# A change to a kernel

A Trainium2 kernel in raw Bass. Each change is traced through the code before it is run; then its result is given, and at the end why.

## The inputs

From the reference program:

~~~python
D_MODEL = 1024
BATCH = 1
SEQ = 256
DEPTH = 4
N_MIXERS = 3
N_FOX_LAYERS = (DEPTH + 2) // 3
N_HGRN_LAYERS = (DEPTH + 1) // 3
N_CONV_LAYERS = DEPTH // 3
FOX_HEADS = 16
FOX_HEAD_DIM = D_MODEL // FOX_HEADS
FOX_BLOCK = 128
FOX_IN_WIDTH = 3 * D_MODEL + FOX_HEADS
FORGET_BIAS_INIT = 1.0
HGRN_EXPAND = 128
HGRN_HEADS = D_MODEL // HGRN_EXPAND
HGRN_KEY_DIM = HGRN_EXPAND
HGRN_VAL_DIM = D_MODEL // HGRN_HEADS
HGRN_KEY_WIDTH = HGRN_HEADS * HGRN_KEY_DIM
HGRN_VAL_WIDTH = HGRN_HEADS * HGRN_VAL_DIM
HGRN_IN_WIDTH = 2 * HGRN_KEY_WIDTH + 2 * HGRN_VAL_WIDTH
HGRN_CHUNK = 64
CONV_WIDTH = 3
N_GROUPS = 4
EXPERTS_PER_GROUP = 8
N_EXPERTS = N_GROUPS * EXPERTS_PER_GROUP
TOP_K = 2
EXPERT_DIM = 256
DEEPNORM_ALPHA = (2 * DEPTH) ** 0.25
DEEPNORM_BETA = (8 * DEPTH) ** -0.25
LN_EPS = 1e-5
RMS_EPS = 1e-6
kernel_name = 'hybrid_fox_hgrn2_shortconv_hmoe_deepnorm'
_drawn_inputs = setup_inputs
def setup_inputs(seed: int = 0) -> dict:
    key = jax.random.key(seed)
    ks = jax.random.split(key, 22)
    d = D_MODEL
    return {
        'x': _normal(ks[0], (BATCH, SEQ, d), 1.0),
        'ln_mix_g': 1.0 + _normal(ks[1], (DEPTH, d), 0.02),
        'ln_mix_b': _normal(ks[2], (DEPTH, d), 0.02),
        'ln_ffn_g': 1.0 + _normal(ks[3], (DEPTH, d), 0.02),
        'ln_ffn_b': _normal(ks[4], (DEPTH, d), 0.02),
        'fox_w_in': _normal(ks[5], (N_FOX_LAYERS, d, FOX_IN_WIDTH), d ** -0.5),
        'fox_b_f': FORGET_BIAS_INIT + _normal(ks[6], (N_FOX_LAYERS, FOX_HEADS), 0.1),
        'fox_w_out': _normal(ks[7], (N_FOX_LAYERS, d, d), d ** -0.5 * DEEPNORM_BETA),
        'hgrn_w_in': _normal(ks[8], (N_HGRN_LAYERS, d, HGRN_IN_WIDTH), d ** -0.5),
        'hgrn_lb_logits': _normal(ks[9], (DEPTH, HGRN_KEY_WIDTH), 0.1),
        'hgrn_norm_g': 1.0 + _normal(ks[10], (N_HGRN_LAYERS, HGRN_VAL_DIM), 0.02),
        'hgrn_w_out': _normal(ks[11], (N_HGRN_LAYERS, HGRN_VAL_WIDTH, d), HGRN_VAL_WIDTH ** -0.5 * DEEPNORM_BETA),
        'conv_w_in': _normal(ks[12], (N_CONV_LAYERS, d, 3 * d), d ** -0.5),
        'conv_w': _normal(ks[13], (N_CONV_LAYERS, CONV_WIDTH, d), CONV_WIDTH ** -0.5),
        'conv_w_out': _normal(ks[14], (N_CONV_LAYERS, d, d), d ** -0.5 * DEEPNORM_BETA),
        'moe_w_group': _normal(ks[15], (DEPTH, d, N_GROUPS), d ** -0.5),
        'moe_b_group': _normal(ks[16], (DEPTH, N_GROUPS), 0.01),
        'moe_w_expert': _normal(ks[17], (DEPTH, d, N_EXPERTS), d ** -0.5),
        'moe_b_expert': _normal(ks[18], (DEPTH, N_EXPERTS), 0.01),
        'moe_w_gate': _normal(ks[19], (DEPTH, N_EXPERTS, d, EXPERT_DIM), d ** -0.5),
        'moe_w_up': _normal(ks[20], (DEPTH, N_EXPERTS, d, EXPERT_DIM), d ** -0.5),
        'moe_w_down': _normal(ks[21], (DEPTH, N_EXPERTS, EXPERT_DIM, d), EXPERT_DIM ** -0.5 * DEEPNORM_BETA),
    }
def setup_inputs(seed=0):
    import zlib
    import numpy as np
    out = dict(_drawn_inputs(seed))
    spreads = {}
    factors = {'fox_b_f': 3.877,
     'hgrn_lb_logits': 6.402,
     'hgrn_norm_g': 7.12,
     'moe_b_group': 8.0,
     'moe_b_expert': 8.0}
    for name, (base, spread) in spreads.items():
        noise = np.random.default_rng([zlib.crc32(name.encode()), seed]).standard_normal(out[name].shape)
        drawn = base * np.exp(spread * noise) if base else spread * noise
        out[name] = __import__('jax').numpy.asarray(drawn.astype(out[name].dtype))
    for name, factor in factors.items():
        out[name] = (out[name] * factor).astype(out[name].dtype)
    return out
~~~

## The kernel

This version passes the check below. Parts that the changes do not touch are left out, as marked.

~~~python
import math
from contextlib import ExitStack
import numpy as np
import concourse.bass as bass
from concourse import mybir
F32 = mybir.dt.float32
I32 = mybir.dt.int32
ACT = mybir.ActivationFunctionType
ALU = mybir.AluOpType
AX = mybir.AxisListType.X
P = 128
D = 1024
KD = D // P
T = 256
TC = T // P
DEPTH = 4
HEADS, HD = 16, 64
# ... lines 18 to 20 left out
NE = NG * EG
ED = 256
FC = ED // P
HB = 512
NH = D // HB
LN_EPS, RMS_EPS = 1e-5, 1e-6
ALPHA = float((2 * DEPTH) ** 0.25)
BIG = 1e30
QE = 4
W = P // QE
NQ = NE // QE
NW = T // W
GU = 4
QU = GU + FC
UNIT = 4096
RING = 6
EARLY = 3
SLOTS = RING + EARLY
# ... lines 39 to 48 left out
MOE_AT = [MIX_AT[l] + MIX_UNITS[KINDS[l]] for l in range(DEPTH)]
PACKED = MOE_AT[-1] + NQ * QU
def slot_plan():
    at, nth, held = {}, {}, [0] * SLOTS
# ... lines 53 to 56 left out
        at[unit], nth[unit] = slot, held[slot]
# ... lines 58 to 66 left out
SLOT_OF, NTH = slot_plan()
# ... lines 68 to 70 left out
NM = NL - DIRECT
def constants():
    i, j = np.arange(P)[:, None], np.arange(P)[None, :]
    parts = {
        "tri": i <= j, "ones": np.ones((P, P)), "strict": i < j,
# ... lines 76 to 81 stand in the diff
    for m in LEVELS:
        block_i, block_j = i // (2 * m), j // (2 * m)
        mid = block_j * 2 * m + m
# ... lines 85 to 91 left out
    at, n = {}, 0
    for name, a in parts.items():
        at[name] = (n, n + a.shape[1])
        n += a.shape[1]
    return np.concatenate([np.asarray(a, np.float32) for a in parts.values()], 1), at
CONST, CONST_AT = constants()
EARLY_AT = 6160
# ... lines 99 to 101 left out
        self.no, self.bank, self.drainer, self.count = {}, {}, {}, {}
        self.of = {"A": 0, "V": 0}
        self.user, self.before = {}, {}
    def add(self, key, bank, drainer):
        self.no[key] = len(self.no) + 1
        self.bank[key], self.drainer[key] = bank, drainer
        self.of[drainer] += 1
        self.count[key] = self.of[drainer]
        self.before[key] = self.user.get(bank)
        self.user[bank] = key
    def mark(self, name, banks):
        self.before[name] = [self.user[b] for b in banks if b in self.user]
def plan():
    f = Fills()
    turn = [0]
    def rot(n, base=0):
        turn[0] += 1
        return base + turn[0] % n
# ... lines 120 to 126 stand in the diff
        if kind == 0:
            for name, drainer in (("q", "A"), ("k", "V")):
                for m in range(4):
                    f.add((name, l, m), rot(8), drainer)
# ... lines 131 to 187 left out
FILLS = plan()
def build(nc, a, out):
    with ExitStack() as ctx:
        def sb(name, shape, dt=F32):
            return ctx.enter_context(nc.sbuf_tensor(name, shape, dt))
        def sem(name):
            return ctx.enter_context(nc.semaphore(name))
# ... lines 195 to 201 stand in the diff
        small = sb("small", [P, 512])
        w_router = sb("w_router", [P, KD, NG + NE])
        b_router = sb("b_router", [P, DEPTH, NG + NE])
        taps = sb("taps", [P, CW, KD])
        most = sb("most", [P, DEPTH], I32)
        psum = ctx.enter_context(nc.psum_tensor("psum", [P, 8, HB], F32))
# ... lines 208 to 213 stand in the diff
        def region(t, at, shape):
            n = int(np.prod(shape))
            v = t[:, at:at + n]
            if len(shape) == 1:
                return v
            names = "abcd"[:len(shape)]
            spec = f"p ({' '.join(names)}) -> p {' '.join(names)}"
            return v.rearrange(spec, **{k: s for k, s in zip(names[:-1], shape[:-1])})
# ... lines 222 to 231 left out
        sm = region(extra, 0, [3, 384])
        pT = region(extra, 1152, [2, 384])
# ... lines 234 to 239 stand in the diff
        i_sb = region(work, 6144, [TC, D])
        sg_sb = region(work, 8192, [TC, D])
# ... lines 242 to 255 left out
        xw = region(work, 0, [2, KD, P])
# ... lines 257 to 262 left out
        stats = region(small, 0, [TC, 2, 6])
        mv = region(small, 24, [TC, 2])
        ve = region(small, 28, [TC])
# ... lines 266 to 271 stand in the diff
        vm4 = region(small, 130, [TC, NG])
        vm = region(small, 146, [TC])
# ... lines 274 to 293 left out
        le = region(work, 5440, [TC, NE])
        ranks = region(work, 5504, [TC, NE])
# ... lines 296 to 308 stand in the diff
        lfz_ready, lfe_ready, lf_ready = sem("lfz_ready"), sem("lfe_ready"), sem("lf_ready")
        nmax_ready, p_ready = sem("nmax_ready"), sem("p_ready")
        fg_ready, log_ready = sem("fg_ready"), sem("log_ready")
        lbx_ready, lbe_ready, diag_ready = sem("lbx_ready"), sem("lbe_ready"), sem("diag_ready")
        sg_ready, qd_ready, kd_ready, sc_ready, ssq_ready, on_ready = (
            sem(n) for n in ("sg_ready", "qd_ready", "kd_ready", "sc_ready", "ssq_ready", "on_ready"))
# ... lines 315 to 318 left out
        MOE = ("sel_ready", "gathered", "xw_ready", "silu_ready", "h_ready", "hT_filled", "hT_ready",
               "y0_ready", "y1_ready", "sel_made")
        first = {n: sem(f"{n}_1") for n in MOE}
        more = {n: sem(f"{n}_n") for n in MOE + ("combined", "shifted")}
# ... lines 323 to 327 left out
        def filled(key):
            return bank_filled, FILLS.no[key]
        def drained(key):
            return drained_by[FILLS.drainer[key]], FILLS.count[key]
        def bank(key, n=HB, at=0):
            return psum[:, FILLS.bank[key], at:at + n]
# ... lines 334 to 338 left out
        def moe_used(l, v):
            return unit_used, NQ * QU * l + v + 1
# ... lines 341 to 356 left out
        def _(sp):
# ... lines 358 to 406 left out
            for c in range(TC):
                sp.dma_start(x[:, c, :], a["x"][0, c * P:(c + 1) * P, :]).then_inc(x_in[c], 16)
            runs = 0
            for l in range(DEPTH):
                mixer(l)
                experts(l)
# ... lines 413 to 419 stand in the diff
        def _(pool):
            def small_loads():
                pool.dma_start(lb_in_sb, a["hgrn_lb_logits"].rearrange("r (p k) -> p r k", k=KD)).then_inc(lb_in, 16)
                pool.dma_start(b_router[:, :, 0:NG], a["moe_b_group"].partition_broadcast(P)).then_inc(b_in, 16)
                pool.dma_start(b_router[:, :, NG:], a["moe_b_expert"].partition_broadcast(P)).then_inc(b_in, 16)
                pool.dma_start(norm_g, a["hgrn_norm_g"][0].partition_broadcast(P)).then_inc(norm_in, 16)
# ... lines 426 to 450 stand in the diff
                    nc.gpsimd.memset(ka[64:66, :, :], 1.0).then_inc(ones_set, 1)
                    pool.wait_ge(ones_set, 2 * (j + 1))
                    pool.wait_ge(*drained(("cum", l)))
                    pool.dma_start(qa[65:66, :, :], cum[0:HEADS, 0:1, :]).then_inc(cum_in, 16)
                    pool.dma_start(ka[64:65, :, :], cum[0:HEADS, 1:2, :]).then_inc(cum_in, 16)
                elif kind == 1:
                    for h in range(HH):
                        pool.wait_ge(*drained(("E", l, h, TC - 1, 1)))
# ... lines 459 to 461 left out
                            nc.gpsimd.tensor_tensor(e, e, k, ALU.mult)
                        e = qk[:, h % 2, 0, NL - 1, :]
# ... lines 464 to 470 stand in the diff
                pe.sem_inc(s, FREE)
            pe.wait_ge(const_in, 16)
            def free(key):
                before = FILLS.before[key]
                for b in before if isinstance(before, list) else [before] if before else []:
                    pe.wait_ge(*drained(b))
            def keep_busy(n, bank_no):
                for _ in range(n):
                    nc.tensor.matmul(psum[:, bank_no, :], ident, const[:, 0:HB], start=True, stop=True)
            def transposes(key, parts):
                free(key)
                for i, t in enumerate(parts):
                    last = nc.tensor.transpose(bank(key, P, i * P), t, ident)
                last.then_inc(bank_filled, 1)
            def x_transposes(j, chunks=range(TC)):
                for c in chunks:
                    if j < 0:
# ... lines 488 to 498 stand in the diff
                for m in range(2):
                    key = (name, l, m0 + m)
                    free(key)
                    for s in range(2):
# ... lines 503 to 508 stand in the diff
            def tokens_unit(l, n, name, h):
                pe.wait_ge(*landed("mix", l, n))
                w = slot("mix", l, n).rearrange("p (k c) -> p k c", k=KD)
                for c in range(TC):
# ... lines 513 to 526 stand in the diff
                    pe.wait_ge(*landed("mix", l, n))
                    w = slot("mix", l, n).rearrange("p (k c) -> p k c", k=KD)
                    for c in range(TC):
                        for k in range(KD):
                            last = nc.tensor.matmul(psum[:, 4 + NH * c + h, :], lhs[:, k, c * P:(c + 1) * P], w[:, k, :],
                                                    start=False, stop=(k == KD - 1), skip_group_check=True)
                        if h == NH - 1:
                            last.then_inc(z_ready, 1)
                    if h == 0:
                        last.then_inc(half_ready, 1)
# ... lines 537 to 542 left out
            def attention(l, j):
# ... lines 544 to 548 left out
                for c in range(TC):
                    for k in range(KD):
                        last = nc.tensor.matmul(bank(key, HEADS, c * HEADS), xT[:, k, c * P:(c + 1) * P], wf[:, k, :],
# ... lines 552 to 569 left out
                for h in range(HEADS + 3):
# ... lines 571 to 576 left out
                    if 2 <= h < HEADS + 2:
# ... lines 578 to 581 left out
                        for i in range(3):
                            last = nc.tensor.transpose(bank(key, P, i * P), sm[:, g % 3, i * P:(i + 1) * P], ident)
                        last.then_inc(bank_filled, 1)
                    if h >= 3:
# ... lines 586 to 592 left out
                        nc.tensor.matmul(bank(key, P, P), pT[:, g % 2, T:3 * P], v_sb[:, 1, pair],
                                         start=False, stop=True).then_inc(bank_filled, 1)
                o_transposes(l, lambda c: drained(("O", l, HEADS - 1)))
                free(("z banks", l))
# ... lines 597 to 603 stand in the diff
                for h in range(NH):
                    for s, name in enumerate(("lb", "omlb")):
                        free((name, l, h))
                        nc.tensor.matmul(bank((name, l, h)), ones, flat[:, s, h * HB:(h + 1) * HB],
                                         start=True, stop=True).then_inc(bank_filled, 1)
# ... lines 609 to 624 left out
                for h in range(HH + 2):
# ... lines 626 to 637 left out
                    if 1 <= h <= HH:
# ... lines 639 to 645 left out
                        for c in range(TC):
# ... lines 647 to 651 left out
                            for i, m in enumerate(LEVELS[:DIRECT]):
                                for b in range(P // (2 * m)):
                                    at = 2 * m * b
                                    last = nc.tensor.matmul(psum[at:at + m, FILLS.bank[key], at + m:at + 2 * m],
# ... lines 656 to 661 left out
                        for c in range(TC):
                            last = nc.tensor.matmul(bank(key, P, c * P), kT[:, g, c * P:(c + 1) * P],
                                                    qT[:, g, c * P:(c + 1) * P], start=True, stop=True)
                        last.then_inc(bank_filled, 1)
                    if h >= 2:
# ... lines 667 to 674 left out
                        nc.tensor.matmul(bank(key, P, P), scT[:, g % 2, 1, :], ih[1],
                                         start=False, stop=True).then_inc(bank_filled, 1)
                o_transposes(l, lambda c: (on_ready, c + 1))
                free(("z banks", l))
# ... lines 679 to 685 stand in the diff
                        weights_unit(l, 2 * i + m, name, 2 * m)
                free(("z banks", l))
# ... lines 688 to 690 left out
            def gather(sems, n, par, half, to=1):
                pe.wait_ge(sems["sel_made"], n + 1)
                if to == 1:
                    pe.wait_ge(sems["xw_ready"], n * 2 + (half + FREE))
                for i in range(4):
                    for c in range(TC):
                        xk = x[:, c, (4 * half + i) * P:(4 * half + i + 1) * P]
                        last = nc.tensor.matmul(psum[:, to, i * P:(i + 1) * P], xk, sel[:, par, c, :],
                                                start=(c == 0), stop=(c == TC - 1))
                last.then_inc(sems["gathered"], 1)
            def quad(sems, n, par, slots, ahead, last_quad):
# ... lines 702 to 704 left out
                        pe.wait_ge(sems["xw_ready"], n * 2 + (2 + FREE))
                        keep_busy(2, 1)
                    if u % (GU // 2) == 0:
                        pe.wait_ge(sems["xw_ready"], n * 2 + (u // (GU // 2) + 1 + FREE))
# ... lines 709 to 753 left out
                if last_quad:
# ... lines 755 to 757 left out
                    last = combine(1)
                else:
                    for h in range(NH):
                        down(h)
                        last = combine(h)
# ... lines 763 to 770 left out
            def experts_more(l, runs):
                with pe.Fori(0, NW - 1) as w:
                    with pe.Fori(0, NQ) as q:
                        n = runs * MORE + w * NQ + q
                        gather(more, n, 0, 0)
                        gather(more, n, 0, 1)
                        quad(more, n, 0, [(ring[:, u, :], (more_in[u], n * 16 + 16)) for u in range(QU)], False, True)
# ... lines 778 to 784 stand in the diff
                    hgrn(l)
                else:
                    convolution(l)
# ... lines 788 to 804 stand in the diff
                pe.wait_ge(picked_ready, l + 1)
                nc.tensor.matmul(bank(key, NE), strict, picked[:, 0, :], start=True, stop=True)
# ... lines 807 to 809 left out
                nc.tensor.matmul(bank(key, NE, 2 * NE), ones, picked[:, 1, :], start=False, stop=True).then_inc(bank_filled, 1)
                keep_busy(2, FILLS.bank["logits", l])
                free(("moe banks", l))
                experts(l)
# ... lines 814 to 824 stand in the diff
            def step(ins):
                steps[0] += 1
                ins.then_inc(act_step, 1)
                act.wait_ge(act_step, steps[0])
# ... lines 829 to 852 stand in the diff
                step(nc.scalar.activation(lf_t, lf_t, ACT.Exp, scale=-1.0))
                nc.scalar.preload_act_table_set("natural_log")
                nc.scalar.activation(lf_t, lf_t, ACT.Ln, bias=1.0).then_inc(lfe_ready, 1)
                nc.scalar.preload_act_table_set("natural_log_exp_and_others")
                for m in range(4):
                    key = ("q", l, m)
                    act.wait_ge(*filled(key))
                    for s in range(2):
                        ins = nc.scalar.activation(qa[0:HD, 4 * m + s:4 * m + s + 3:2, :],
# ... lines 862 to 882 left out
            def hgrn(l):
# ... lines 884 to 904 left out
                for h in range(HH + 2):
# ... lines 906 to 913 left out
                    if h >= 2:
# ... lines 915 to 917 left out
                        for c in range(TC):
                            ins = nc.scalar.activation(square[:, c, :], bank(("pv", l, g), P, c * P), ACT.Square,
                                                       accum_out=ssq[:, c, g:g + 1])
                        ins.then_inc(ssq_ready, 1)
                inverse_roots(ssq, ssq_t, rms, ssqe_ready, 1, rms_seed)
                o_drains(l)
            def convolution(l):
                act.wait_ge(pad_set, 1)
# ... lines 926 to 958 stand in the diff
            nc.scalar.preload_act_table_set("natural_log_exp_and_others")
# ... lines 960 to 962 left out
            act.dma_start(const[:, 0:tables], a["const"][:, 0:tables]).then_inc(tables_in, 16)
# ... lines 964 to 982 left out
        def _(dve):
            v = nc.vector
            steps = [0]
            def step(ins):
                steps[0] += 1
                ins.then_inc(dve_step, 1)
                dve.wait_ge(dve_step, steps[0])
# ... lines 990 to 1003 stand in the diff
                step(v.tensor_tensor(tmp, tmp, val, ALU.mult))
# ... lines 1005 to 1033 stand in the diff
                dve.wait_ge(*filled(key))
                v.tensor_tensor(lf_z, bank(key, TC * HEADS).rearrange("p (c h) -> p c h", c=TC),
                                bf.unsqueeze(1).to_broadcast([P, TC, HEADS]), ALU.add).then_inc(drained_by["V"], 1)
                dve.wait_ge(*drained(key))
# ... lines 1038 to 1041 left out
                for m in range(4):
                    key = ("k", l, m)
                    dve.wait_ge(*filled(key))
                    for s in range(2):
                        ins = v.tensor_copy(ka[0:HD, 4 * m + s:4 * m + s + 3:2, :],
# ... lines 1047 to 1052 left out
                v.tensor_scalar(cum[0:HEADS, 1, :], c16, -1.0, None, ALU.mult).then_inc(drained_by["V"], 1)
# ... lines 1054 to 1062 left out
                        v.tensor_tensor(s, causal, bank(key, 3 * P), ALU.subtract).then_inc(drained_by["V"], 1)
# ... lines 1064 to 1240 left out
            def quad(sems, n, ahead):
                if ahead:
                    ahead()
                dve.wait_ge(sems["silu_ready"], n + 1)
                v.tensor_tensor(h_sb, silu_g, psum[:, 0, ED:2 * ED], ALU.mult).then_inc(sems["h_ready"], 1)
                dve.wait_ge(sems["hT_filled"], n + (1 + FREE))
                v.tensor_copy(hT, psum[:, 3, :].rearrange("p (i s) -> p i s", i=FC + TC)).then_inc(sems["hT_ready"], 1)
                dve.wait_ge(sems["unit_used"], n * QU + (GU + 1 + spare(sems)))
                v.tensor_copy(y_sb[:, 0:HB], psum[:, 2, :]).then_inc(sems["y0_ready"], 1)
# ... lines 1250 to 1259 left out
            def experts_more(l, runs):
                dve.wait_ge(z_ready, TC * (2 * l + 2))
                with dve.Fori(0, NW - 1) as w:
                    v.tensor_scalar(rank, rank, float(-W), None, ALU.add).then_inc(more["shifted"], 1)
                    with dve.Fori(0, NQ) as q:
                        n = runs * MORE + w * NQ + q
                        dve.wait_ge(more["shifted"], runs * (NW - 1) + w + 1)
                        dve.wait_ge(more["combined"], n + FREE)
                        select(more, n, q * QE, 0)
                        quad(more, n, None)
            for sems in (first, more):
# ... lines 1271 to 1276 stand in the diff
                    attention(l, KINDS[:l].count(0))
                elif KINDS[l] == 1:
# ... lines 1279 to 1285 left out
                runs = more_path(dve, l, runs, experts_more)
                dve.wait_ge(more["combined"], runs * MORE + FREE)
# ... lines 1288 to 1294 stand in the diff
    w_in = {0: inputs["fox_w_in"], 1: inputs["hgrn_w_in"], 2: inputs["conv_w_in"]}
    w_out = {0: inputs["fox_w_out"], 1: inputs["hgrn_w_out"], 2: inputs["conv_w_out"]}
    for l in range(DEPTH):
# ... lines 1298 to 1307 left out
        moe = units[MOE_AT[l]:MOE_AT[l] + NQ * QU].reshape(NQ, QU, P, UNIT)
        both = moe[:, :GU].reshape(NQ, GU, P, 2, QE, KD // GU, ED)
        for t, name in enumerate(("moe_w_gate", "moe_w_up")):
            both[:, :, :, t] = inputs[name][l].reshape(NQ, QE, GU, KD // GU, P, ED).transpose(0, 2, 4, 1, 3, 5)
# ... lines 1312 to 1323 stand in the diff
    out = nc.dram_tensor("out", (1, T, D), F32, kind="ExternalOutput").ap()
    build(nc, aps, out)
    r = run_bass_kernel_spmd(nc, [{f"in_{n}": v for n, v in arrays.items()}], core_ids=[0])
    return r.results[0]["out"]
~~~

## The check

Each version is built for the chip and then run in the instruction-level simulator with its race detector on. The run must end, and the outputs must be finite and agree with the reference within bounds. A version can fail by a data race, a semaphore race, a deadlock, NaN or inf, wrong values, a read of memory that it has not written, or a refusal by the build. The simulator fills memory that was never written with NaN and refuses most reads of bytes that still belong to an earlier tile.

## Change 1, to the kernel above

~~~diff
--- before.py
+++ after.py
@@ -76,6 +76,7 @@
         "alpha": np.eye(P) * ALPHA,
         "causal": np.concatenate([(j > i) * BIG, np.zeros((P, P)), (j > i) * BIG], 1),
         "iota": np.broadcast_to(np.arange(W) + 1, (P, W)),
+        "eps": np.full((P, 1), LN_EPS),
         "rev": np.broadcast_to(EG - np.arange(EG), (P, EG)),
     }
     spans, masks = [], []
@@ -120,7 +121,7 @@
     def transposed_x(j):
         for c in range(TC):
             for half in range(2):
-                f.add(("xT", j, c, half), rot(4), "V" if (c, half) == (1, 1) else "A")
+                f.add(("xT", j, c, half), rot(4), "AV"[c])
     transposed_x(-1)
     for l in range(DEPTH):
         kind = KINDS[l]
@@ -195,7 +196,7 @@
         ring = sb("ring", [P, RING, UNIT])
         x = sb("x", [P, TC, D])
         xT = sb("xT", [P, KD, T])
-        affine = sb("affine", [P, 2, D])
+        affine_t = sb("affine_t", [P, 2 * DEPTH, 2, KD])
         const = sb("const", [P, CONST.shape[1]])
         work = sb("work", [P, EARLY_AT + EARLY * UNIT])
         extra = work[:, O_AT + TC * D:]
@@ -208,6 +209,7 @@
         def table(name):
             return const[:, CONST_AT[name][0]:CONST_AT[name][1]]
         ident, ones, tri, strict = (table(n) for n in ("ident", "ones", "tri", "strict"))
+        ln_eps = table("eps")
         alpha_i, causal, iota, rev = (table(n) for n in ("alpha", "causal", "iota", "rev"))
         spans = table("spans")
         masks = const[:, CONST_AT["masks"][0]:CONST_AT["ident"][1]]
@@ -234,6 +236,8 @@
         psums = region(extra, 1920, [HEADS, TC])
         nmax = region(extra, 1952, [3, TC])
         rsum = region(extra, 1958, [2, TC])
+        oT = region(work, 0, [KD, T])
+        affine = region(work, EARLY_AT, [2, D])
         qT = region(work, 0, [HH, T])
         kT = region(work, 2048, [HH, T])
         fg = region(work, 4096, [TC, D])
@@ -266,6 +270,7 @@
         lnv = region(small, 30, [TC])
         rstd = region(small, 32, [TC])
         nt = region(small, 34, [TC])
+        nmr = region(small, 36, [TC])
         lg = region(small, 40, [TC, NG + NE])
         gm = region(small, 112, [TC])
         eq = region(small, 114, [TC, EG])
@@ -296,13 +301,14 @@
         const_in, b_in, w_r_in, wf_in, taps_in, lb_in, cum_in, norm_in = (
             sem(n) for n in ("const_in", "b_in", "w_r_in", "wf_in", "taps_in", "lb_in", "cum_in", "norm_in"))
         x_in = [sem(f"x_in{c}") for c in range(TC)]
-        affine_in, tables_in = sem("affine_in"), sem("tables_in")
+        affine_in, last_in, tables_in = sem("affine_in"), sem("last_in"), sem("tables_in")
         unit_in = [sem(f"unit_in{s}") for s in range(SLOTS)]
         part_in, half_in = [sem(f"part_in{s}") for s in range(1, PARTS)], sem("half_in")
         unit_used, half_ready = sem("unit_used"), sem("half_ready")
         bank_filled = sem("bank_filled")
         drained_by = {"A": sem("drained_act"), "V": sem("drained_dve")}
-        x_ready, z_ready = sem("x_ready"), sem("z_ready")
+        x_ready, z_ready = [sem(f"x_ready{c}") for c in range(TC)], sem("z_ready")
+        nmr_ready, last_ready = sem("nmr_ready"), sem("last_ready")
         var_ready, seed_ready = sem("var_ready"), sem("seed_ready")
         ones_set = sem("ones_set")
         dve_step, act_step = sem("dve_step"), sem("act_step")
@@ -413,7 +419,7 @@
                 runs = more_path(sp, l, runs, experts_more)
                 sp.wait_ge(more["unit_used"], runs * (MORE * QU) + FREE)
             for c in range(TC):
-                sp.wait_ge(x_ready, 2 * (TC * (2 * DEPTH - 1) + c + 1))
+                sp.wait_ge(last_ready, 2 * (c + 1))
                 sp.dma_start(out[0, c * P:(c + 1) * P, :], x[:, c, :]).then_inc(out_written, 16)
             sp.wait_ge(out_written, 16 * TC)
         @block.gpsimd
@@ -426,25 +432,28 @@
                 for w in range(CW):
                     pool.dma_start(taps[:, w, :], a["conv_w"][0, w].rearrange("(k p) -> p k", p=P),
                                    allow_slow_non_contiguous=True).then_inc(taps_in, 16)
-            def load_affine(j):
-                l, names = j // 2, (("ln_mix_g", "ln_mix_b"), ("ln_ffn_g", "ln_ffn_b"))[j % 2]
-                if j:
-                    pool.wait_ge(x_ready, 2 * TC * j)
-                for g, name in enumerate(names):
-                    pool.dma_start(affine[:, g, :], a[name][l].partition_broadcast(P)).then_inc(affine_in, 16)
+            def load_last_affine():
+                l = DEPTH - 1
+                pool.wait_ge(*moe_used(l, [v for v in range(NQ * QU) if SLOT_OF["moe", l, v] == RING][-1]))
+                for g, name in enumerate(("ln_ffn_g", "ln_ffn_b")):
+                    pool.dma_start(affine[:, g, :], a[name][l].partition_broadcast(P)).then_inc(last_in, 16)
+            pool.dma_start(affine_t[:].rearrange("p j g k -> p (j g k)"), a["affine"]).then_inc(affine_in, 16)
             for l in range(DEPTH):
                 kind, j = KINDS[l], KINDS[:l].count(KINDS[l])
                 if kind == 0:
+                    if l:
+                        pool.wait_ge(x_ready[1], 4 * l - 2)
                     pool.dma_start(wf, a["fox_w_f"][j].rearrange("(k p) c -> p k c", p=P)).then_inc(wf_in, 16)
                     pool.dma_start(bf, a["fox_b_f"][j].partition_broadcast(P)).then_inc(wf_in, 16)
                 if l == 0:
                     pool.wait_ge(part_in[-1], 16)
                     small_loads()
-                load_affine(2 * l)
                 if l:
                     pool.wait_ge(*filled(("logits", l - 1)))
                 pool.dma_start(w_router[:, :, 0:NG], a["moe_w_group"][l].rearrange("(k p) c -> p k c", p=P)).then_inc(w_r_in, 16)
                 pool.dma_start(w_router[:, :, NG:], a["moe_w_expert"][l].rearrange("(k p) c -> p k c", p=P)).then_inc(w_r_in, 16)
+                if l:
+                    pool.wait_ge(x_ready[1], 4 * l)
                 if kind == 0:
                     nc.gpsimd.memset(qa[64:66, :, :], 1.0).then_inc(ones_set, 1)
                     pool.wait_ge(*drained(("f", l)))
@@ -464,7 +473,7 @@
                         nc.gpsimd.tensor_tensor(e, e, kT[:, h, 0:P], ALU.mult).then_inc(kd_ready, 1)
                 else:
                     nc.gpsimd.memset(zT[:, :, 0:CW - 1], 0.0).then_inc(pad_set, 1)
-                load_affine(2 * l + 1)
+            load_last_affine()
         @block.tensor
         def _(pe):
             for s in (first["hT_filled"], more["hT_filled"], more["unit_used"], more["combined"]):
@@ -488,11 +497,12 @@
                         pe.wait_ge(x_in[c], 16)
                     for half in range(2):
                         if j >= 0:
-                            pe.wait_ge(x_ready, 2 * (TC * j + c) + half + 1)
+                            pe.wait_ge(x_ready[c], 2 * j + half + 1)
                         transposes(("xT", j, c, half), [x[:, c, (4 * half + i) * P:(4 * half + i + 1) * P] for i in range(4)])
-            def wait_xT(j, c=TC - 1):
-                pe.wait_ge(*drained(("xT", j, c, 0)))
-                pe.wait_ge(*drained(("xT", j, c, 1)))
+            def wait_xT(j, c, k=None):
+                if k is None or k % (KD // 2) == 0:
+                    for half in range(2) if k is None else [k // (KD // 2)]:
+                        pe.wait_ge(*drained(("xT", j, c, half)))
             def weights_unit(l, n, name, m0):
                 pe.wait_ge(*landed("mix", l, n))
                 w = slot("mix", l, n).rearrange("p (s k c) -> p s k c", s=HB // P, k=KD)
@@ -503,6 +513,9 @@
                         if (l, n) == (0, 0) and 2 * m + s:
                             pe.wait_ge(part_in[2 * m + s - 1], 16)
                         for k in range(KD):
+                            if (n, m, s) == (0, 0, 0):
+                                for c in range(TC):
+                                    wait_xT(2 * l - 1, c, k)
                             last = nc.tensor.matmul(bank(key, T, s * T), w[:, 2 * m + s, k, :], xT[:, k, :],
                                                     start=(k == 0), stop=(k == KD - 1))
                     last.then_inc(bank_filled, 1)
@@ -513,14 +526,16 @@
                     key = (name, l, h, c)
                     free(key)
                     for k in range(KD):
+                        if n == 0:
+                            wait_xT(2 * l - 1, c, k)
                         last = nc.tensor.matmul(bank(key), xT[:, k, c * P:(c + 1) * P], w[:, k, :],
                                                 start=(k == 0), stop=(k == KD - 1))
                     last.then_inc(bank_filled, 1)
             def residual(chunks=range(TC)):
                 for c in chunks:
-                    for h in range(NH):
-                        nc.tensor.matmul(psum[:, 4 + NH * c + h, :], alpha_i, x[:, c, h * HB:(h + 1) * HB],
-                                         start=True, stop=False, skip_group_check=True)
+                    for k in range(KD):
+                        nc.tensor.matmul(psum[:, 4 + NH * c + k // 4, k % 4 * P:(k % 4 + 1) * P], xT[:, k, c * P:(c + 1) * P], alpha_i,
+                                         start=(k % 4 == 0), stop=False, skip_group_check=True)
             def output_projection(l, lhs):
                 for h in range(NH):
                     n = IN_UNITS[KINDS[l]] + h
@@ -597,7 +612,7 @@
                 residual()
                 pe.wait_ge(*drained(("oT", l, 1, 0)))
                 pe.wait_ge(*drained(("oT", l, 1, 1)))
-                output_projection(l, xT)
+                output_projection(l, oT)
             def hgrn(l):
                 pe.wait_ge(diag_ready, 2)
                 flat = lb_diag.rearrange("p s m k -> p s (m k)")
@@ -679,7 +694,7 @@
                 residual()
                 pe.wait_ge(*drained(("oT", l, 1, 0)))
                 pe.wait_ge(*drained(("oT", l, 1, 1)))
-                output_projection(l, xT)
+                output_projection(l, oT)
             def convolution(l):
                 for i, name in enumerate("bch"):
                     for m in range(2):
@@ -778,7 +793,6 @@
             x_transposes(-1)
             runs = 0
             for l in range(DEPTH):
-                wait_xT(2 * l - 1)
                 if KINDS[l] == 0:
                     attention(l, KINDS[:l].count(0))
                 elif KINDS[l] == 1:
@@ -788,17 +802,15 @@
                 pe.wait_ge(w_r_in, 32 * (l + 1))
                 free(("xT", 2 * l, 0, 0))
                 keep_busy(3, FILLS.bank["xT", 2 * l, 0, 0])
+                x_transposes(2 * l)
+                free(("logits", l))
                 for c in range(TC):
-                    x_transposes(2 * l, [c])
-                    wait_xT(2 * l, c)
-                    if c == 0:
-                        free(("logits", l))
                     for k in range(KD):
+                        wait_xT(2 * l, c, k)
                         last = nc.tensor.matmul(bank(("logits", l), NG + NE, c * 64), xT[:, k, c * P:(c + 1) * P],
                                                 w_router[:, k, :], start=(k == 0), stop=(k == KD - 1))
-                    if c == TC - 1:
-                        last.then_inc(bank_filled, 1)
-                    residual([c])
+                last.then_inc(bank_filled, 1)
+                residual()
                 key = ("rank", l)
                 free(key)
                 keep_busy(2, FILLS.bank[key])
@@ -814,11 +826,8 @@
                 runs = more_path(pe, l, runs, experts_more)
                 if l < DEPTH - 1:
                     free(("xT", 2 * l + 1, 0, 0))
-                    keep_busy(4, FILLS.bank["xT", 2 * l + 1, 0, 0])
-                    x_transposes(2 * l + 1, [0])
-                    free(("xT", 2 * l + 1, 1, 0))
-                    keep_busy(3, FILLS.bank["xT", 2 * l + 1, 1, 0])
-                    x_transposes(2 * l + 1, [1])
+                    keep_busy(3, FILLS.bank["xT", 2 * l + 1, 0, 0])
+                    x_transposes(2 * l + 1)
         @block.scalar
         def _(act):
             steps = [0]
@@ -829,24 +838,38 @@
             def drain(key, dst, src, func=ACT.Copy, **kw):
                 act.wait_ge(*filled(key))
                 nc.scalar.activation(dst, src, func, **kw).then_inc(drained_by["A"], 1)
+            def scaled(j, k, dst, src):
+                return nc.scalar.activation(dst, src, ACT.Identity, scale=affine_t[:, j, 0, k:k + 1], bias=affine_t[:, j, 1, k:k + 1])
             def x_drains(j):
-                for c in range(TC):
-                    for half in range(2):
-                        key = ("xT", j, c, half)
-                        if FILLS.drainer[key] == "A":
-                            drain(key, xT[:, 4 * half:4 * half + 4, c * P:(c + 1) * P],
-                                  bank(key).rearrange("p (k t) -> p k t", k=4))
+                for half in range(2):
+                    key = ("xT", j, 0, half)
+                    if j < 0:
+                        drain(key, xT[:, 4 * half:4 * half + 4, 0:P], bank(key).rearrange("p (k t) -> p k t", k=4))
+                        continue
+                    act.wait_ge(*filled(key))
+                    for i in range(4):
+                        ins = scaled(j, 4 * half + i, xT[:, 4 * half + i, 0:P], bank(key, P, i * P))
+                    ins.then_inc(drained_by["A"], 1)
             def o_drains(l):
                 for c in range(TC):
                     key = ("oT", l, c, 0)
-                    drain(key, xT[:, 0:4, c * P:(c + 1) * P], bank(key).rearrange("p (k t) -> p k t", k=4))
-            def inverse_roots(of, mid, to, ready, n, done):
+                    drain(key, oT[:, 0:4, c * P:(c + 1) * P], bank(key).rearrange("p (k t) -> p k t", k=4))
+            def inverse_roots(of, mid, to, ready, n, done, **kw):
                 act.wait_ge(ready, n)
-                step(nc.scalar.activation(mid, of, ACT.Ln))
+                step(nc.scalar.activation(mid, of, ACT.Ln, **kw))
                 nc.scalar.activation(to, mid, ACT.Exp, scale=-0.5).then_inc(done, 1)
             def norm(j):
+                def normalised(c):
+                    act.wait_ge(nmr_ready, j + 1)
+                    for h in range(NH):
+                        nc.scalar.activation(x[:, c, h * HB:(h + 1) * HB], psum[:, 4 + NH * c + h, :], ACT.Identity,
+                                             scale=rstd[:, c:c + 1], bias=nmr[:, c:c + 1]).then_inc(x_ready[c], 1)
                 for c in range(TC):
-                    inverse_roots(ve[:, c:c + 1], lnv[:, c:c + 1], rstd[:, c:c + 1], var_ready, TC * j + c + 1, seed_ready)
+                    inverse_roots(mv[:, c, 1:2], lnv[:, c:c + 1], rstd[:, c:c + 1], var_ready, TC * j + c + 1, seed_ready, bias=ln_eps)
+                    if c == 0 and j % 2 == 0:
+                        normalised(0)
+                if j % 2 and j < 2 * DEPTH - 1:
+                    normalised(0)
             def attention(l, j):
                 act.wait_ge(lfz_ready, j + 1)
                 step(nc.scalar.activation(lf_t, lf_z, ACT.Abs))
@@ -926,33 +949,35 @@
                 for name, to in (("b", bT), ("c", zT[:, :, CW - 1:PADT])):
                     for m in range(4):
                         drain((name, l, m), to[:, 2 * m:2 * m + 2, :], bank((name, l, m)).rearrange("p (m t) -> p m t", m=2))
-            def tokens(sems, n, par, half, at=1):
+            def tokens(l, sems, n, par, half, at=1):
                 act.wait_ge(sems["gathered"], n * 2 + half + 1)
-                nc.scalar.activation(xw[:, par, 4 * half:4 * half + 4, :], psum[:, at, :].rearrange("p (k s) -> p k s", k=4),
-                                     ACT.Copy).then_inc(sems["xw_ready"], 1)
-            def quad(sems, n, par, ahead):
+                for i in range(4):
+                    ins = scaled(2 * l, 4 * half + i, xw[:, par, 4 * half + i, :], psum[:, at, i * P:(i + 1) * P])
+                ins.then_inc(sems["xw_ready"], 1)
+            def quad(l, sems, n, par, ahead):
                 act.wait_ge(sems["unit_used"], n * QU + (GU + spare(sems)))
                 nc.scalar.activation(silu_g, psum[:, 0, 0:ED], ACT.Silu).then_inc(sems["silu_ready"], 1)
                 if ahead:
-                    tokens(sems, n + 1, 1 - par, 0)
-                    tokens(sems, n + 1, 1 - par, 1)
+                    tokens(l, sems, n + 1, 1 - par, 0)
+                    tokens(l, sems, n + 1, 1 - par, 1)
                 act.wait_ge(sems["unit_used"], n * QU + (QU + spare(sems)))
                 nc.scalar.activation(y_sb[:, HB:D], psum[:, 3, :], ACT.Copy).then_inc(sems["y1_ready"], 1)
             def experts(l):
-                tokens(first, l * NQ, 0, 0)
-                tokens(first, l * NQ, 0, 1, 2)
+                tokens(l, first, l * NQ, 0, 0)
+                tokens(l, first, l * NQ, 0, 1, 2)
                 with act.Fori(0, NQ // 2 - 1) as i:
                     for par in range(2):
-                        quad(first, i * 2 + (l * NQ + par), par, True)
+                        quad(l, first, i * 2 + (l * NQ + par), par, True)
                 for par in range(2):
-                    quad(first, l * NQ + NQ - 2 + par, par, par == 0)
+                    quad(l, first, l * NQ + NQ - 2 + par, par, par == 0)
             def experts_more(l, runs):
                 with act.Fori(0, NW - 1) as w:
                     with act.Fori(0, NQ) as q:
                         n = runs * MORE + w * NQ + q
-                        tokens(more, n, 0, 0)
-                        tokens(more, n, 0, 1)
-                        quad(more, n, 0, False)
+                        tokens(l, more, n, 0, 0)
+                        tokens(l, more, n, 0, 1)
+                        quad(l, more, n, 0, False)
+            act.wait_ge(affine_in, 16)
             for sems in (first, more):
                 act.sem_inc(sems["xw_ready"], FREE)
                 act.sem_inc(sems["y1_ready"], FREE)
@@ -990,14 +1015,23 @@
             def over(t, n):
                 return t.unsqueeze(len(t.shape)).to_broadcast([*t.shape, n])
             def x_drains(j):
-                key = ("xT", j, 1, 1)
-                dve.wait_ge(*filled(key))
-                v.tensor_copy(xT[:, 4:8, P:T], bank(key).rearrange("p (k t) -> p k t", k=4)).then_inc(drained_by["V"], 1)
+                for half in range(2):
+                    key = ("xT", j, 1, half)
+                    dve.wait_ge(*filled(key))
+                    if j < 0:
+                        v.tensor_copy(xT[:, 4 * half:4 * half + 4, P:T],
+                                      bank(key).rearrange("p (k t) -> p k t", k=4)).then_inc(drained_by["V"], 1)
+                        continue
+                    for i in range(4):
+                        k = 4 * half + i
+                        ins = v.tensor_scalar(xT[:, k, P:T], bank(key, P, i * P), affine_t[:, j, 0, k:k + 1],
+                                              affine_t[:, j, 1, k:k + 1], ALU.mult, ALU.add)
+                    ins.then_inc(drained_by["V"], 1)
             def o_drains(l):
                 for c in range(TC):
                     key = ("oT", l, c, 1)
                     dve.wait_ge(*filled(key))
-                    v.tensor_copy(xT[:, 4:8, c * P:(c + 1) * P],
+                    v.tensor_copy(oT[:, 4:8, c * P:(c + 1) * P],
                                   bank(key).rearrange("p (k t) -> p k t", k=4)).then_inc(drained_by["V"], 1)
             def refine(y, val, tmp):
                 step(v.tensor_tensor(tmp, y, y, ALU.mult))
@@ -1005,29 +1039,55 @@
                 step(v.tensor_scalar(tmp, tmp, -0.5, 1.5, ALU.mult, ALU.add))
                 step(v.tensor_tensor(y, y, tmp, ALU.mult))
             def norm(j):
-                dve.wait_ge(affine_in, 32 * (j + 1))
+                z = [[psum[:, 4 + NH * c + h, :] for h in range(NH)] for c in range(TC)]
+                def statistics(c):
+                    dve.wait_ge(z_ready, TC * j + c + 1)
+                    step(v.bn_stats(stats[:, c, 1, :], z[c][1]))
+                    v.bn_aggr(mv[:, c, :], stats[:, c, :, :]).then_inc(var_ready, 1)
+                    dve.wait_ge(var_ready, TC * j + c + 1)
+                def root(c):
+                    dve.wait_ge(seed_ready, TC * j + c + 1)
+                    y, var, tmp = rstd[:, c:c + 1], mv[:, c, 1:2], nt[:, c:c + 1]
+                    step(v.scalar_tensor_tensor(out=tmp, in0=var, scalar=LN_EPS, in1=y, op0=ALU.add, op1=ALU.mult))
+                    step(v.scalar_tensor_tensor(out=tmp, in0=tmp, scalar=-0.5, in1=y, op0=ALU.mult, op1=ALU.mult))
+                    step(v.scalar_tensor_tensor(out=y, in0=tmp, scalar=1.5, in1=y, op0=ALU.add, op1=ALU.mult))
+                def shift(c):
+                    v.scalar_tensor_tensor(out=nmr[:, c:c + 1], in0=mv[:, c, 0:1], scalar=-1.0, in1=rstd[:, c:c + 1],
+                                           op0=ALU.mult, op1=ALU.mult).then_inc(nmr_ready, 1)
+                def normalised(c):
+                    for h in range(NH):
+                        v.tensor_scalar(x[:, c, h * HB:(h + 1) * HB], z[c][h], mv[:, c, 0:1], rstd[:, c:c + 1],
+                                        ALU.subtract, ALU.mult).then_inc(x_ready[c], 1)
                 dve.wait_ge(half_ready, j + 1)
                 for c in range(TC):
-                    v.bn_stats(stats[:, c, 0, :], psum[:, 4 + NH * c, :])
-                for c in range(TC):
-                    dve.wait_ge(z_ready, TC * j + c + 1)
-                    z = [psum[:, 4 + NH * c + h, :] for h in range(NH)]
-                    step(v.bn_stats(stats[:, c, 1, :], z[1]))
-                    step(v.bn_aggr(mv[:, c, :], stats[:, c, :, :]))
-                    v.tensor_scalar(ve[:, c:c + 1], mv[:, c, 1:2], LN_EPS, None, ALU.add).then_inc(var_ready, 1)
-                    for h in range(NH):
-                        ins = v.scalar_tensor_tensor(out=x[:, c, h * HB:(h + 1) * HB], in0=z[h], scalar=mv[:, c, 0:1],
-                                                     in1=affine[:, 0, h * HB:(h + 1) * HB], op0=ALU.subtract, op1=ALU.mult)
-                    step(ins)
-                    dve.wait_ge(seed_ready, TC * j + c + 1)
-                    y, val, tmp = rstd[:, c:c + 1], ve[:, c:c + 1], nt[:, c:c + 1]
-                    step(v.tensor_scalar(tmp, y, y, val, ALU.mult, ALU.mult))
-                    step(v.tensor_scalar(tmp, tmp, -0.5, 1.5, ALU.mult, ALU.add))
-                    step(v.tensor_tensor(y, y, tmp, ALU.mult))
-                    for h in range(NH):
-                        xh = x[:, c, h * HB:(h + 1) * HB]
-                        v.scalar_tensor_tensor(out=xh, in0=xh, scalar=rstd[:, c:c + 1], in1=affine[:, 1, h * HB:(h + 1) * HB],
-                                               op0=ALU.mult, op1=ALU.add).then_inc(x_ready, 1)
+                    v.bn_stats(stats[:, c, 0, :], z[c][0])
+                if j == 2 * DEPTH - 1:
+                    dve.wait_ge(last_in, 32)
+                    for c in range(TC):
+                        statistics(c)
+                        for h in range(NH):
+                            ins = v.scalar_tensor_tensor(out=x[:, c, h * HB:(h + 1) * HB], in0=z[c][h], scalar=mv[:, c, 0:1],
+                                                         in1=affine[:, 0, h * HB:(h + 1) * HB], op0=ALU.subtract, op1=ALU.mult)
+                        step(ins)
+                        root(c)
+                        for h in range(NH):
+                            xh = x[:, c, h * HB:(h + 1) * HB]
+                            v.scalar_tensor_tensor(out=xh, in0=xh, scalar=rstd[:, c:c + 1], in1=affine[:, 1, h * HB:(h + 1) * HB],
+                                                   op0=ALU.mult, op1=ALU.add).then_inc(last_ready, 1)
+                elif j % 2:
+                    statistics(0)
+                    statistics(1)
+                    root(0)
+                    shift(0)
+                    root(1)
+                    normalised(1)
+                else:
+                    statistics(0)
+                    root(0)
+                    shift(0)
+                    statistics(1)
+                    root(1)
+                    normalised(1)
             def attention(l, j):
                 key = ("f", l)
                 dve.wait_ge(wf_in, 32 * (j + 1))
@@ -1271,6 +1331,7 @@
                 dve.sem_inc(sems["h_ready"], FREE)
                 dve.sem_inc(sems["y0_ready"], FREE)
             x_drains(-1)
+            dve.wait_ge(affine_in, 16)
             runs = 0
             for l in range(DEPTH):
                 if KINDS[l] == 0:
@@ -1288,7 +1349,7 @@
                 norm(2 * l + 1)
                 if l < DEPTH - 1:
                     x_drains(2 * l + 1)
-INS = ["x", "ln_mix_g", "ln_mix_b", "ln_ffn_g", "ln_ffn_b", "fox_b_f", "hgrn_lb_logits", "hgrn_norm_g", "conv_w",
+INS = ["x", "ln_ffn_g", "ln_ffn_b", "fox_b_f", "hgrn_lb_logits", "hgrn_norm_g", "conv_w",
        "moe_w_group", "moe_b_group", "moe_w_expert", "moe_b_expert"]
 def packed(inputs):
     units = np.empty((PACKED, P, UNIT), np.float32)
@@ -1312,12 +1373,16 @@
         moe[:, :GU] = both.reshape(NQ, GU, P, UNIT)
         moe[:, GU:] = inputs["moe_w_down"][l].reshape(NQ, QE, FC, P, NH, HB).transpose(0, 4, 3, 2, 1, 5).reshape(NQ, NH, P, UNIT)
     return units
+def packed_affine(inputs):
+    rows = [[inputs[f"ln_{sub}_{name}"][l] for name in "gb"] for l in range(DEPTH) for sub in ("mix", "ffn")]
+    return np.ascontiguousarray(np.asarray(rows, np.float32).reshape(2 * DEPTH, 2, KD, P).transpose(3, 0, 1, 2).reshape(P, -1))
 def kernel(**inputs):
     import concourse.bacc as bacc
     from concourse.bass_utils import run_bass_kernel_spmd
     nc = bacc.Bacc("TRN2", target_bir_lowering=False, num_devices=1)
     arrays = {n: np.ascontiguousarray(inputs[n]) for n in INS}
     arrays["const"] = CONST
+    arrays["affine"] = packed_affine(inputs)
     arrays["units"] = packed({n: np.asarray(v) for n, v in inputs.items()})
     arrays["fox_w_f"] = np.ascontiguousarray(np.asarray(inputs["fox_w_in"])[:, :, 3 * D:])
     aps = {n: nc.dram_tensor(f"in_{n}", v.shape, mybir.dt.from_np(v.dtype), kind="ExternalInput").ap() for n, v in arrays.items()}
~~~

### Trace

1. Hunks in order.
   - `eps` column is added to the constants. All xT chunk 1 fills are now drained by V, and chunk 0 by A.
   - `affine` moves to `region(work, EARLY_AT, [2, D])`, and `affine_t` `[P, 8, 2, 8]` is new.
   - `oT` is at work 0..2047, and `nmr` at small 36..37.
   - `x_ready` becomes one semaphore per chunk. `last_in`, `nmr_ready` and `last_ready` are new.
   - The sp output wait moves to `last_ready`. Pool loads and waits are rearranged.
   - PE: `wait_xT` goes per half into the projections, and `residual` reads xT. Attention and hgrn project from `oT`.
   - ACT: scaled drains, `normalised(0)`, and an affine in `tokens`. DVE: scaled drains and a new `norm`.
   - Host: `packed_affine`.

2. Algebra. x now holds the normalised value without gain and shift, and xT holds the affine one. `packed_affine` gives rows in order j = 2l + sub, reshaped `(8, 2, KD, P).transpose(3, 0, 1, 2)`, so feature 128k+p sits at `[p, j, g, k]`. That matches `affine_t[:, j, 0, k:k+1]` and the 128 columns of the DMA. For j = -1 both drains copy, which suits the raw input.

3. Do other readers of x lose the affine? `gather` reads x, and `tokens` applies `scaled(2 * l, ...)` with feature on the partition, the right row for the mix norm. An empty slot now holds the shift instead of 0. That is finite, and a selection with no token for the slot should give it no weight; the combine lines are left out. Logits and residual read xT.

4. `residual`: lhsT is `xT[:, k, chunk]` and rhs is `alpha_i`, so the product is alpha·x[t, 128k+c] at columns k%4·128 of bank 4+2c+k//4. The start flag is set at k = 0 and 4 only. Does a block without start add to stale data? The Trainium skill's PSUM page says `first_mm` clears the bits of the whole 2 KiB bank, and a later matmul without it overwrites where the bit is clear. So k = 1..3 overwrite, and the projection's `start=False` then accumulates.

5. xT ordering, since `wait_xT(2 * l - 1)` left the layer loop. `weights_unit` with n = 0, m = 0, s = 0 waits at k = 0 and k = 4 for both chunks, covering all four drains. `tokens_unit` with n = 0 waits per chunk. In attention the `f` matmuls also read xT. Lines 544 to 548, which precede them, are left out. The printed plan enters q and k first, while DVE drains `f` before k, so `f` fits inside the q/k sequence, after a q fill. That places unit 0 ahead of it, though the left-out lines decide. In the MoE half, the logits loop waits for both halves of each chunk before `residual()`.

6. Drain counts: the plan adds c0h0, c0h1 on A and c1h0, c1h1 on V. ACT drains halves 0, 1 of chunk 0 and DVE halves 0, 1 of chunk 1, one increment each on the last of four instructions. Both engines are strict FIFO, so the last increment covers the other three.

7. `x_ready`: ACT adds 2 to `x_ready[0]` per norm, DVE 2 to `x_ready[1]`. After norm j each is 2(j+1). PE waits `2 * j + half + 1`: for j=0, 1 and 2; for j=6, 13 and 14. Norm 7 uses `last_ready` to 4, and sp waits 2 then 4. The values agree.

8. `norm` even: DVE does statistics(0), root(0), shift(0), then statistics(1). ACT does Ln/Exp for c0, waits `nmr_ready` j+1, normalises chunk 0, then does c1. DVE's shift needs only the c0 seed, so there is no cycle. Odd: ACT does both roots first, and DVE takes statistics 0 and 1 before root(0). That does not cycle either. At j=6 the wait is 7, after seven shifts. Norm 7 needs none.

9. PSUM sharing: ACT reads banks 4 and 5 while DVE reads 6 and 7. Could DVE still be in 4 or 5? Its bn_stats of chunk 0 precede `var_ready`, on which ACT waits. PE's next writes to 4..7 come after all four transposes, whose `x_ready` waits cover both readers.

10. Writes of x by ACT: PE's reads of x chunk 0 precede its z increment; DVE waits on z before `var_ready`, and ACT follows that. For the extra expert path, DVE waits `more["combined"]` before `norm`, so ACT is held through it.

11. Root arithmetic: tmp=(var+eps)y, then -0.5·tmp·y, then (tmp+1.5)y. This is the Newton step. Each is followed by `step`, so the read-after-write is semaphored. `nmr` is -mean·rstd, used with scale rstd: correct. `nt` ends at 35 and `lg` starts at 40, so 36..37 meets no printed region.

12. `ln_eps` is in const. Is it loaded when ACT reads it? ACT starts `tables_in`, and its own wait is not visible. ACT's read follows `var_ready`, hence PE's residual with `alpha_i`. A PE wait for the constants before that use orders ACT too; the exact split is in left-out lines.

13. `oT` overlays work 0..2047, in hgrn `qT`. PE transposes o after all score matmuls, and drains wait for those fills, so the qT reads are over. In attention `o_transposes` waits for the last O drain. Is `o` itself there? `extra` begins after O_AT+2048; O_AT is left out, while the hgrn regions reach 10240. The next writer, `xw`, waits `gathered`, issued after the projection on in-order PE.

14. Pool: `x_ready[1]` ≥ 4l-2 is norm 2l-2, the point the removed `load_affine(2l-1)` held. Then 4l, norm 2l-1, stands before the memsets into work. The router reload waits for `logits` of l-1, its last reader. No cycle appears.

15. `load_last_affine` waits for the last MoE unit in slot RING of layer 3. Floats 6160..8207 lie within that slot's 6160..10255. DVE waits `last_in` 32, two DMAs of 16. The extra path uses `ring` only.

16. Operands: Identity with `[P, 1]` scale and bias, and tensor_scalar with two fp32 pointers and one PSUM input, are legal; the Trainium skill's VectorE page wants both pointer scalars of one dtype, and they are. SBUF shrinks by 7.5 KiB per partition.

17. No printed fault appears. The riskiest access is PE's xT read once the layer-wide wait is gone, closed by `wait_xT(2 * l - 1, c, k)` on unit 0. The unseen lines around attention and const loading keep some doubt. The forecast is a pass.

Verdict before the run: it passes the check (chance of passing: 80 in 100).

### Result

The version passed the check.

## Why change 1 passed

A near version failed with a data race:

~~~text
RaceCondition: Single-core race (core 0)
WRITE(work) without proper synchronization with prior op READ(work) which is PE instruction #2452, but this WRITE is only synchronized with PE instructions through #2446. The current op is SDMA packets on SWDGE queue 0 (qPoolDynamic) engines 0,1,2,3,4,5,6,7,8,9,10,11,12,13,14,15 (#18 on engine 0).
Prior Instruction I-4429 :  PE Matmult out=[dt.float32@psum_set+3584:[[4096, 128], [1, 512]]] in=[dt.float32@ring_set+6656:[[24576, 128], [1, 512]], dt.float32@work_set+5520:[[18448, 128], [1, 128]]] start_tensor_calc=False stop_tensor_calc=False tile_size=(128, 128) tile_position=(0, 0) 
[cut]
~~~

From that version to this one:

~~~diff
--- before.py
+++ after.py
@@ -443,5 +443,5 @@
                 if kind == 0:
                     if l:
-                        pool.wait_ge(x_ready[0], 4 * l - 2)
+                        pool.wait_ge(x_ready[1], 4 * l - 2)
                     pool.dma_start(wf, a["fox_w_f"][j].rearrange("(k p) c -> p k c", p=P)).then_inc(wf_in, 16)
                     pool.dma_start(bf, a["fox_b_f"][j].partition_broadcast(P)).then_inc(wf_in, 16)
@@ -454,5 +454,5 @@
                 pool.dma_start(w_router[:, :, NG:], a["moe_w_expert"][l].rearrange("(k p) c -> p k c", p=P)).then_inc(w_r_in, 16)
                 if l:
-                    pool.wait_ge(x_ready[0], 4 * l)
+                    pool.wait_ge(x_ready[1], 4 * l)
                 if kind == 0:
                     nc.gpsimd.memset(qa[64:66, :, :], 1.0).then_inc(ones_set, 1)
~~~

The change splits `x_ready` by chunk, so each Pool wait must now name the chunk whose increments follow the last reader. The line that keeps this right is `pool.wait_ge(x_ready[1], 4 * l - 2)` ahead of the `wf` and `bf` loads.

In an even norm ACT runs `normalised(0)` straight after the c = 0 root, and that needs from PE, past `half_ready`, only chunk 0's `z_ready`. PE may still be projecting h = 1 of chunk 1. `x_ready[1]` comes from DVE after `statistics(1)`, whose wait `TC * j + c + 1` needs chunk 1's `z_ready`, incremented on the last k of h = 1.

The near version waited on `x_ready[0]`. Its message fits exactly: `psum_set+3584` is 7·512, bank 7, so c = 1, h = 1. `ring_set+6656` is 4096 + 5·512, so k = 5. Chunk 0's last matmul is then #2446 and k = 5 of chunk 1 is #2452.

The writer is likely the l = 3 `wf` or `bf` load, after a wait for 10, met by norm 4 of the convolution layer. The region lines are not printed, so the message supplies the overlap with `work`.

In odd norms `normalised(0)` follows both roots, so the second differing wait looks harmless for these PE reads (not run alone). The code decides this: a semaphore orders only what precedes its increment.

On a chip. No chip run of this version is shown, and a pass in the simulator leaves that open.

The trace in hindsight. Step 14 came nearest: it placed "x_ready[1] ≥ 4l-2" at norm 2l-2 correctly, but never asked why chunk 1 and not chunk 0, which is what the near run tests. Step 8 had the fact needed: ACT normalises chunk 0 before chunk 1's root. Step 17 named PE's xT read as riskiest; the shown failure was at the Pool loads instead.

Step 6's "last of four instructions" holds for j ≥ 0; at j = -1 each drain is one instruction. The other recounted numbers hold.

Step 5 (place of the `f` matmuls), step 12 (constant loading) and part of steps 3 and 13 rested on left-out lines. The pass settles those doubts for the simulator.

To carry over. When one progress semaphore is split per chunk, check for every buffer-reuse wait that the chosen chunk's increment comes after the last reader of all chunks, in each order the producers use.
